# A change to a kernel

A Trainium2 kernel in raw Bass. Each change is traced through the code before it is run; then its result is given, and at the end why.

## The inputs

From the reference program:

~~~python
D_MODEL = 1024
BATCH = 1
SEQ = 512
DEPTH = 1
ATTN_HEADS = 8
ATTN_KV_HEADS = 2
HEAD_DIM = 64
ATTN_WIDTH = ATTN_HEADS * HEAD_DIM
WINDOW = 128
ATTN_BLOCK = 128
N_BUCKETS = 32
MAX_DISTANCE = 128
SSD_HEADS = 8
SSD_HEAD_DIM = 64
SSD_INNER = SSD_HEADS * SSD_HEAD_DIM
SSD_STATE = 128
SSD_GROUPS = 2
SSD_CONV = 4
SSD_CHUNK = 128
MIX_WIDTH = ATTN_WIDTH + SSD_INNER
PEER_HEADS = 8
N_KEYS = 128
N_EXPERTS = N_KEYS * N_KEYS
PEER_KEY_DIM = 256
PEER_HALF = PEER_KEY_DIM // 2
PEER_TOPK = 16
PEER_BLOCK = 128
EPS = 1e-6
KV_COLS = ATTN_KV_HEADS * HEAD_DIM
XBC_COLS = SSD_INNER + 2 * SSD_GROUPS * SSD_STATE
OFF_K = ATTN_WIDTH
OFF_V = OFF_K + KV_COLS
OFF_Z = OFF_V + KV_COLS
OFF_XBC = OFF_Z + SSD_INNER
OFF_DT = OFF_XBC + XBC_COLS
IN_COLS = OFF_DT + SSD_HEADS
kernel_name = 'hymba_swa_ssd_peer_block'
_drawn_inputs = setup_inputs
def setup_inputs(seed: int = 0) -> dict:
    key = jax.random.key(seed)
    ks = jax.random.split(key, 20)
    f32 = jnp.float32
    nrm = lambda k, shape, scale: (jax.random.normal(k, shape, f32) * scale)
    dt0 = jnp.exp(jax.random.uniform(ks[5], (DEPTH, SSD_HEADS), f32)
                  * (math.log(0.1) - math.log(0.001)) + math.log(0.001))
    return {
        'x': nrm(ks[0], (BATCH, SEQ, D_MODEL), 1.0),
        'norm_mix': 1.0 + nrm(ks[1], (DEPTH, D_MODEL), 0.05),
        'w_in': nrm(ks[2], (DEPTH, D_MODEL, IN_COLS), D_MODEL ** -0.5),
        'conv_w': nrm(ks[3], (DEPTH, SSD_CONV, XBC_COLS), SSD_CONV ** -0.5),
        'conv_b': nrm(ks[4], (DEPTH, XBC_COLS), 0.02),
        'dt_bias': dt0 + jnp.log(-jnp.expm1(-dt0)),
        'a_log': jnp.log(jax.random.uniform(ks[6], (DEPTH, SSD_HEADS), f32, 1.0, 16.0)),
        'd_skip': 1.0 + nrm(ks[7], (DEPTH, SSD_HEADS), 0.1),
        'ssd_norm_w': 1.0 + nrm(ks[8], (DEPTH, SSD_INNER), 0.05),
        'attn_sinks': nrm(ks[9], (DEPTH, ATTN_HEADS), 1.0),
        'w_out': nrm(ks[10], (DEPTH, MIX_WIDTH, D_MODEL), MIX_WIDTH ** -0.5),
        'rel_bias': nrm(ks[11], (N_BUCKETS, ATTN_HEADS), 0.5),
        'norm_ffn': 1.0 + nrm(ks[12], (DEPTH, D_MODEL), 0.05),
        'w_query': nrm(ks[13], (DEPTH, D_MODEL, PEER_HEADS * PEER_KEY_DIM), D_MODEL ** -0.5),
        'sub_keys1': nrm(ks[14], (DEPTH, N_KEYS, PEER_HALF), PEER_HALF ** -0.5),
        'sub_keys2': nrm(ks[15], (DEPTH, N_KEYS, PEER_HALF), PEER_HALF ** -0.5),
        'expert_down': nrm(ks[16], (DEPTH, N_EXPERTS, D_MODEL), D_MODEL ** -0.5),
        'expert_up': nrm(ks[17], (DEPTH, N_EXPERTS, D_MODEL), PEER_HEADS ** -0.5),
        'norm_final': 1.0 + nrm(ks[18], (D_MODEL,), 0.05),
    }
def setup_inputs(seed=0):
    import zlib
    import numpy as np
    out = dict(_drawn_inputs(seed))
    spreads = {}
    factors = {'attn_sinks': 3.907}
    for name, (base, spread) in spreads.items():
        noise = np.random.default_rng([zlib.crc32(name.encode()), seed]).standard_normal(out[name].shape)
        drawn = base * np.exp(spread * noise) if base else spread * noise
        out[name] = __import__('jax').numpy.asarray(drawn.astype(out[name].dtype))
    for name, factor in factors.items():
        out[name] = (out[name] * factor).astype(out[name].dtype)
    return out
~~~

## The kernel

This version passes the check below. Parts that the changes do not touch are left out, as marked.

~~~python
import math
from contextlib import ExitStack
import numpy as np
import concourse.bass as bass
from concourse import mybir
ALU = mybir.AluOpType
ACT = mybir.ActivationFunctionType
AX = mybir.AxisListType
F32 = mybir.dt.float32
I32 = mybir.dt.int32
U32 = mybir.dt.uint32
P = 128
D = 1024
KT = D // P
SEQ = 512
NT = SEQ // P
HEADS, KV_HEADS, HD = 8, 2, 64
WINDOW = 128
N_BUCKETS, MAX_DISTANCE = 32, 128
SH, SP, SN, SG = 8, 64, 128, 2
SR = SH // SG
CONV = 4
XBC = SH * SP + 2 * SG * SN
NXB = XBC // P
PH, NK, TOPK = 8, 128, 16
# ... lines 26 to 28 left out
NEG = -1e30
LOWEST = -3.0e38
LW = 3 * P
# ... lines 32 to 36 left out
def layer(nc, x, w_in_blocks, w_dt, norm_mix, conv_w, conv_b, dt_bias, a_log, d_skip, ssd_norm_w, sinks, w_out,
          rel_bias, bucket_line, norm_ffn, w_query, keys1_t, keys2_t, expert_down, expert_up, norm_final, out):
    line_dram = nc.dram_tensor("line_scratch", (P, HEADS * LW), F32, kind="Internal").ap()
    with ExitStack() as ctx:
        def sb(name, shape, dt=F32):
            return ctx.enter_context(nc.sbuf_tensor(name, shape, dt))
        SEMS = {}
        def sem(name):
            if name not in SEMS:
                SEMS[name] = ctx.enter_context(nc.semaphore(name))
            return SEMS[name]
        arena = sb("arena", [P, 24 * D])
        arena2 = sb("arena2", [P, 6 * D])
        wq = sb("wq", [P, KT, PH * 2 * P])
        h = sb("h", [P, NT, D])
        def slot(i, n=1, of=arena):
            return of[:, i * D:(i + n) * D]
# ... lines 54 to 60 left out
        v_sb = arena[:, 23 * D:23 * D + NT * P].rearrange("p (t c) -> p t c", t=NT)
        wo = slot(0, 8).rearrange("p (k c) -> p k c", k=KT)
        bias = slot(0, 2, arena2).rearrange("p (h k) -> p h k", h=HEADS)
# ... lines 64 to 70 stand in the diff
        xend = slot(10)[:, 0:512]
        bnat = slot(10)[:, 512:768]
        cbT = slot(10)[:, 768:1024]
        decay = slot(11).rearrange("p (g c) -> p g c", g=SG)
        mix = slot(12)
        mixT = slot(13).rearrange("p (k t) -> p k t", k=KT)
        y1 = arena[:, 23 * D + 512:24 * D]
# ... lines 78 to 80 left out
        xn2 = slot(16, 2).rearrange("p (b c) -> p b c", b=2)
        xn2T = slot(18).rearrange("p (k t) -> p k t", k=KT)
# ... lines 83 to 92 left out
        part = one[:, 704:736].rearrange("p (s k) -> p s k", s=2)
        pick = one[:, 736:752]
        score = slot(21, 2).rearrange("p (j n) -> p j n", j=2 * PH)
        hit = slot(23)[:, 0:512].rearrange("p (s k a) -> p s k a", s=2, k=TOPK)
# ... lines 97 to 102 stand in the diff
        gate = keep[:, 256:512].rearrange("p (b m) -> p b m", b=2)
# ... lines 104 to 110 stand in the diff
        wmix = sb("wmix", [P, KT])
        early = slot(2, 1, arena2)
        w_dt_sb = early[:, 0:64].rearrange("p (k c) -> p k c", k=KT)
        cw = early[:, 64:96].rearrange("p (w j) -> p w j", w=CONV)
        cb = early[:, 96:104]
        rb = sb("rb", [N_BUCKETS + 1, HEADS])
        hrow = sb("hrow", [P, 4, SH])
        ss = sb("ss", [P, 16])
        dtv = sb("dtv", [P, 8, NT * SH])
        sm = sb("sm", [P, 12, SH])
# ... lines 121 to 124 left out
        iota16 = keep[:, 856:872]
        iota16i = sb("iota16i", [P, TOPK], I32)
        inow = keep[:, 768:784].bitcast(I32).rearrange("p (b i) -> p b i", b=2)
        gnow, pre, gel = (keep[:, 784 + 16 * i:800 + 16 * i].rearrange("p (b i) -> p b i", b=2) for i in range(3))
        sq = sb("sq", [P, 8])
        actv = sb("actv", [P, 2, GROUP])
        ps = [ctx.enter_context(nc.psum_tensor(f"ps{i}", [P, 512], F32)) for i in range(8)]
        PT = (4, 7, 0, 1)
        block = ctx.enter_context(nc.Block())
        def link(eng, ins, name, count):
            count[name] = count.get(name, 0) + 1
            ins.then_inc(sem(name), 1)
            eng.wait_ge(sem(name), count[name])
        LOADS = {}
        def tile_steps(eng, t, iteration, middle=lambda t, n: None):
            with eng.Fori(0, 3) as r:
                iteration(t, r)
            middle(t + 1, 0)
            iteration(t, 3)
            middle(t + 1, 1)
            with eng.Fori(4, 6) as r:
                iteration(t, r)
            middle(t + 1, 2)
            iteration(t, 6)
            iteration(t, 7)
        @block.sync
        def _(sp):
            for t in range(NT):
                sp.dma_start(h[:, t, :], x[0, t * P:(t + 1) * P, :]).then_inc(sem(f"x_in{t}"), 16)
                if t == 0:
                    sp.dma_start(buckets, bucket_line).then_inc(sem("line_in"), 16)
                    sp.dma_start(rb[0:N_BUCKETS, :], rel_bias).then_inc(sem("line_in"), 16)
                    sp.dma_start(wmix[:], norm_mix).then_inc(sem("wmix_in"), 16)
            for b in range(NBLK):
                if b >= RING:
                    sp.wait_ge(sem("block_used"), b - RING + 1)
                sp.dma_start(ring[:, b % RING], w_in_blocks[b].rearrange("p (k c) -> p k c", k=KT)
                             ).then_inc(sem(f"ring{b % RING}"), 16)
                if b == 2:
                    sp.dma_start(cw, conv_w).then_inc(sem("conv_in"), 16)
                    sp.dma_start(cb, conv_b).then_inc(sem("conv_in"), 16)
                if b == 3:
                    sp.dma_start(w_dt_sb, w_dt.rearrange("p (k c) -> p k c", k=KT)).then_inc(sem("wdt_in"), 16)
# ... lines 168 to 183 stand in the diff
            sp.dma_start(w_fin, norm_final.to_broadcast([P, D])).then_inc(sem("wffn_in"), 16)
            for t in range(NT):
                sp.wait_ge(sem("final_ready"), t + 1)
                sp.dma_start(out[0, t * P:(t + 1) * P, :], xn2[:, t % 2, :]).then_inc(sem(f"stored{t}"), 16)
            for t in range(NT):
                sp.wait_ge(sem(f"stored{t}"), 16)
        @block.gpsimd
# ... lines 191 to 216 stand in the diff
                        gp.nop(nofuse=True)
# ... lines 218 to 229 stand in the diff
        @block.scalar
        def _(act):
            n = {}
            def copy(o, i, name="act_step", func=ACT.Copy, **kw):
                link(act, nc.scalar.activation(o, i, func, **kw), name, n)
# ... lines 235 to 242 stand in the diff
            for n_step, b in enumerate(STEPS):
                act.wait_ge(sem("step_ps"), n_step + 1)
                src = ps[n_step % 4]
                if b == DT:
# ... lines 247 to 254 stand in the diff
                    copy(v_sb, src[:].rearrange("p (t c) -> p t c", t=NT), "proj_out")
                else:
                    copy(zs[:, :, (b - B_Z) * P:(b - B_Z + 1) * P], src[:].rearrange("p (t c) -> p t c", t=NT),
                         "proj_out", ACT.Silu)
                if b == B_K + 3:
                    act.wait_ge(sem("conv_in"), 32)
                    for j in range(NXB):
                        act.wait_ge(sem("conv_done"), j + 1)
                        copy(xconv[:, j, :], xconv[:, j, :], "conv_act", ACT.Silu, bias=cb[:, j:j + 1])
                if b == B_V:
# ... lines 265 to 270 stand in the diff
                    act.wait_ge(sem("y_done"), c)
                copy(sm[:, 0, :], ps[7][:, 0:8], "acum_sb")
                copy(sm[:, 1, :], ps[7][:, 0:8], "decays", ACT.Exp)
                copy(sm[:, 2, :], ps[7][:, 8:16], "decays", ACT.Exp)
                act.wait_ge(sem("to_end"), c + 1)
                copy(sm[:, 3, :], sm[:, 4, :], "decays", ACT.Exp)
# ... lines 277 to 286 stand in the diff
                k0 = 0 if c else P
                for hh in range(HEADS):
                    copy(prob[:, hh, k0:], prob[:, hh, k0:], "prob_exp", ACT.Exp, bias=sm[:, 6, hh:hh + 1],
                         accum_out=sm[:, 8, hh:hh + 1])
                copy(sm[:, 9, :], sm[:, 7, :], "prob_exp", ACT.Exp)
                for b in range(4):
                    if c:
                        act.wait_ge(sem("pt_ps"), c + 1)
                        copy(probT[:, b, :], ps[PT[b]][:], "pt_sb")
                    else:
# ... lines 297 to 302 stand in the diff
            def score_keys(t, part):
# ... lines 304 to 325 stand in the diff
            def experts(t, r):
                q = t * PH + r
                if not (t == NT - 1 and isinstance(r, int) and r == PH - 1):
                    exp_gates(q + 1)
                for half in range(2):
                    g = 2 * q + half
                    act.wait_ge(sem("dots"), 8 * g + 16)
                    nc.scalar.activation(gel[:, half], pre[:, half], ACT.Gelu).then_inc(sem("gelu"), 1)
                    act.wait_ge(sem("act_ready"), g + 1)
                    for i in range(GROUP):
# ... lines 336 to 344 stand in the diff
                final = xn2[:, t % 2, :]
                copy(final[:, 0:512], ps[4 + 2 * (t % 2)][:], "fin_sq", ACT.Square, accum_out=ss[:, 12:13])
                copy(final[:, 512:], ps[5 + 2 * (t % 2)][:], "fin_sq", ACT.Square, accum_out=ss[:, 13:14])
        @block.vector
        def _(dve):
            n = {}
            v = nc.vector
            def go(ins, name="dve_step"):
                link(dve, ins, name, n)
            def rms(o, i, width, name):
                cols = o.shape[1]
                m, t = sq[:, 0:cols], sq[:, 4:4 + cols]
                go(v.tensor_scalar(m, i, 1.0 / width, EPS, ALU.mult, ALU.add))
                go(v.tensor_scalar(t.bitcast(I32), m.bitcast(I32), 1, None, ALU.logical_shift_right))
                go(v.tensor_scalar(o.bitcast(I32), t.bitcast(I32), -1.0, float(0x5f3759df), ALU.mult, ALU.add))
                for step in range(3):
                    go(v.tensor_tensor(t, o, m, ALU.mult))
                    go(v.tensor_tensor(t, t, o, ALU.mult))
                    go(v.tensor_scalar(t, t, -0.5, 1.5, ALU.mult, ALU.add))
                    go(v.tensor_tensor(o, o, t, ALU.mult), name if step == 2 else "dve_step")
# ... lines 365 to 372 stand in the diff
                for b in range(2):
                    go(v.tensor_tensor(xnT[:, 4 * b:4 * b + 4, t * P:(t + 1) * P],
                                       ps[2 * (t % 2) + b][:].rearrange("p (k t) -> p k t", k=4),
                                       wmix[:, 4 * b:4 * b + 4].unsqueeze(2).to_broadcast([P, 4, P]), ALU.mult), "xT_sb")
            dve.wait_ge(sem("conv_in"), 32)
            dve.wait_ge(sem("const"), LOADS["const"])
            dve.wait_ge(sem("line_out"), 16)
# ... lines 380 to 386 left out
            dve.wait_ge(sem("proj_out"), NXB + 1)
# ... lines 388 to 403 left out
            go(v.scalar_tensor_tensor(acc, acc, 2.0, s, ALU.mult, ALU.mult))
            go(v.scalar_tensor_tensor(dt, u, 0.0, acc, ALU.max, ALU.add))
            go(v.tensor_tensor(as4(a), as4(dt), br(1), ALU.mult))
# ... lines 407 to 412 stand in the diff
                return z.unsqueeze(2).to_broadcast([P, SH, SP])
            def add_projection(c):
# ... lines 415 to 425 stand in the diff
                for g in range(SG):
                    dve.wait_ge(sem("seg_ps"), SG * c + g + 1)
                    go(v.tensor_tensor(decay[:, g].rearrange("p (r l) -> p r l", r=SR),
                                       ps[2 + g][:].rearrange("p (r l) -> p r l", r=SR),
                                       sm[:, 0, SR * g:SR * g + SR].unsqueeze(2).to_broadcast([P, SR, P]),
                                       ALU.subtract), "seg_sb")
# ... lines 432 to 439 stand in the diff
                if c:
                    go(v.tensor_tensor(heads(y2), heads(ps[5][:]), per_head(sm[:, 1, :]), ALU.mult))
                    go(v.tensor_tensor(y1, y1, y2, ALU.add))
                    go(v.tensor_tensor(heads(state[:]), heads(state[:]), per_head(sm[:, 2, :]), ALU.mult))
                    go(v.tensor_tensor(state[:], state[:], ps[6][:], ALU.add), "state_ready")
                else:
# ... lines 446 to 453 stand in the diff
                    src = ps[b][:].rearrange("p (h k) -> p h k", h=2)
                    go(v.scalar_tensor_tensor(prob[:, 2 * b:2 * b + 2, k0:], src[:, :, k0:], float(HD) ** -0.5,
                                              bias[:, 2 * b:2 * b + 2, k0:], ALU.mult, ALU.add), "score_sb")
                go(v.tensor_reduce(sm[:, 10, :], prob[:, :, k0:], AX.X, ALU.max))
# ... lines 458 to 463 stand in the diff
                go(v.tensor_tensor(sm[:, 11, :], sm[:, 8, :], sm[:, 9, :], ALU.add))
# ... lines 465 to 481 stand in the diff
                v.max_index(where[:, 0:8], vals[:, 0:8], values)
                v.drain()
                v.match_replace(values, vals[:, 0:8], values, LOWEST)
                v.drain()
                v.max(vals[:, 8:16], values)
                v.drain()
                v.max_index(where[:, 8:16], vals[:, 8:16], values)
            def search_halves(r):
                v.drain()
                v.tensor_copy(pair.rearrange("p s n -> p (s n)"),
                              score.rearrange("p j n -> p (j n)")[:, bass.ds(r * 2 * NK, 2 * NK)])
                v.drain()
                for s_ in range(2):
                    top16(pair[:, s_, :], pval[:, s_, :], pidx[:, s_, :])
                v.drain()
                v.tensor_copy(pidf, pidx)
            def search_sums(r, b):
                v.tensor_tensor(sums.rearrange("p (a b) -> p a b", a=TOPK),
                                pval[:, 0, :].unsqueeze(2).to_broadcast([P, TOPK, TOPK]),
                                pval[:, 1, :].unsqueeze(1).to_broadcast([P, TOPK, TOPK]), ALU.add)
                v.drain()
                top16(sums, tval, tpos)
                v.drain()
                v.tensor_scalar(digit[:, 0, :], tpos, 4, None, ALU.logical_shift_right)
                v.tensor_scalar(digit[:, 1, :], tpos, 15, None, ALU.bitwise_and)
                v.drain()
                v.tensor_copy(digf, digit)
                v.drain()
                v.tensor_tensor(hit, digf.unsqueeze(3).to_broadcast([P, 2, TOPK, TOPK]),
                                iota16.unsqueeze(1).unsqueeze(1).to_broadcast([P, 2, TOPK, TOPK]), ALU.is_equal)
                v.drain()
                v.tensor_tensor(hit, hit, pidf.unsqueeze(2).to_broadcast([P, 2, TOPK, TOPK]), ALU.mult)
                v.drain()
                v.tensor_reduce(part, hit, AX.X, ALU.add)
# ... lines 516 to 522 stand in the diff
                v.reciprocal(gsum[:, 1:2], gsum[:, 0:1])
# ... lines 524 to 530 stand in the diff
                settle = (r + 1, t % 2) if not (late and r + 1 >= PH) else (r + 1 - PH, (t + 1) % 2)
                find = (r + 2, t % 2) if not (late and r + 2 >= PH) else (r + 2 - PH, (t + 1) % 2)
# ... lines 533 to 535 left out
                if late and r == PH - 2 and t + 1 < NT:
                    dve.wait_ge(sem("s_sb"), 4 * (t + 2))
                for half in range(2):
                    g = 2 * q + half
                    for i in range(GROUP):
                        dve.wait_ge(sem(f"down{i}"), 16 * g + 16)
                        v.tensor_tensor_reduce(down[:, i, :], down[:, i, :], xn2[:, t % 2, :], 1.0, 0.0,
                                               ALU.mult, ALU.add, pre[:, half, i:i + 1]).then_inc(sem("dots"), 1)
                    dve.wait_ge(sem("gelu"), g + 1)
                    dve.wait_ge(sem("gnow_ready"), g + 1)
                    v.tensor_tensor(actv[:, half], gel[:, half], gnow[:, half], ALU.mult
                                    ).then_inc(sem("act_ready"), 1)
                    if half == 0:
# ... lines 549 to 554 stand in the diff
            def finish(t):
                final = xn2[:, t % 2, :]
                acc = ps[4 + 2 * (t % 2)], ps[5 + 2 * (t % 2)]
                dve.wait_ge(sem("fin_sq"), 2 * t + 2)
                go(v.tensor_tensor(ss[:, 14:15], ss[:, 12:13], ss[:, 13:14], ALU.add))
                rms(ss[:, 15:16], ss[:, 14:15], D, "dve_step")
# ... lines 561 to 577 stand in the diff
            mm = nc.tensor.matmul
            pe.wait_ge(sem("const"), LOADS["const"])
            for t in range(NT):
# ... lines 581 to 583 left out
                for k in range(KT):
                    last = nc.tensor.transpose(ps[2 * (t % 2) + k // 4][:, (k % 4) * P:(k % 4 + 1) * P],
                                               xn[:, t % 2, k * P:(k + 1) * P], ident[:])
                last.then_inc(sem("xT_ps"), 1)
            pe.wait_ge(sem("xT_sb"), 2 * NT)
            for n_step, b in enumerate(STEPS):
                bank = ps[n_step % 4]
                if n_step >= 4:
                    pe.wait_ge(sem("proj_out"), n_step - 3)
                if b == DT:
                    pe.wait_ge(sem("wdt_in"), 16)
                    for t in range(NT):
                        for k in range(KT):
                            last = mm(bank[:, t * SH:(t + 1) * SH], xnT[:, k, t * P:(t + 1) * P], w_dt_sb[:, k, :],
                                      start=(k == 0), stop=(k == KT - 1))
                    last.then_inc(sem("step_ps"), 1)
# ... lines 600 to 602 left out
                if b < B_V:
                    for k in range(KT):
                        last = mm(bank[:], w[:, k, :], xnT[:, k, :], start=(k == 0), stop=(k == KT - 1))
                else:
                    for t in range(NT):
                        for k in range(KT):
                            last = mm(bank[:, t * P:(t + 1) * P], xnT[:, k, t * P:(t + 1) * P], w[:, k, :],
                                      start=(k == 0), stop=(k == KT - 1))
# ... lines 611 to 624 stand in the diff
            a = dtv[:, 7, :]
            def out_projection(c):
                pe.wait_ge(sem("mixT_sb"), 2 * c + 2)
                pe.wait_ge(sem("wo_in"), 16)
                for b in range(2):
                    for k in range(KT):
# ... lines 631 to 636 stand in the diff
                mm(ps[7][:, 0:8], tri[:], ac, start=True, stop=True)
                mm(ps[7][:, 8:16], ones[:], ac, start=True, stop=True).then_inc(sem("acum_ps"), 1)
# ... lines 639 to 642 left out
                for g in range(SG):
                    last = mm(ps[1][:, (2 + g) * P:(3 + g) * P], xconv[:, 4 + g, tc], xconv[:, 6 + g, tc],
                              start=True, stop=True)
                last.then_inc(sem("nat_ps"), 1)
                if c:
# ... lines 648 to 659 stand in the diff
                if c:
                    pe.wait_ge(sem("state_ready"), c)
# ... lines 662 to 668 left out
                pe.wait_ge(sem("lm_ready"), SG * (c + 1))
                for hh in range(SH):
                    last = mm(ps[4][:, hh * SP:(hh + 1) * SP], decay[:, hh // SR, (hh % SR) * P:(hh % SR + 1) * P],
                              xdt[:, hh * SP:(hh + 1) * SP], start=True, stop=True)
                last.then_inc(sem("y_ps"), 1)
                k0 = 0 if c else P
                for hh in range(HEADS):
                    half = slice(HD * (hh // 4), HD * (hh // 4) + HD)
                    last = mm(ps[hh // 2][:, (hh % 2) * 256 + k0:(hh % 2) * 256 + 256],
                              qkT[half, 1 + hh % 4, tc], qkT[half, 0, c * P - P + k0:(c + 1) * P], start=True, stop=True)
                last.then_inc(sem("score_ps"), 1)
                if c:
# ... lines 681 to 687 stand in the diff
                                                   prob[:, hh, kb * P:(kb + 1) * P], ident[:])
                last.then_inc(sem("pt_ps"), 1)
                pe.wait_ge(sem("pt_sb"), 4 * c + 4)
                for hh in range(HEADS):
                    for kb in range(0 if c else 1, 2):
                        i = (hh % 2) * 2 + kb
                        last = mm(ps[2][:, hh * HD:(hh + 1) * HD], probT[:, hh // 2, i * P:(i + 1) * P],
# ... lines 695 to 736 stand in the diff
                    g = t * (SLOTS // GROUP) + 2 * r + half
                    for i in range(GROUP):
                        pe.wait_ge(sem("diag"), 8 * g + i + 1)
                        pe.wait_ge(sem(f"up{i}"), 16 * g + 16)
# ... lines 741 to 748 stand in the diff
                elif t == 0:
                    pe.wait_ge(sem("h_mixed"), NT)
                for b in range(2):
                    mm(ps[4 + 2 * (t % 2) + b][:], ident[:], h[:, t, b * 512:(b + 1) * 512], start=True, stop=False,
                       skip_group_check=True)
# ... lines 754 to 808 left out
~~~

## The check

Each version is built for the chip and then run in the instruction-level simulator with its race detector on. The run must end, and the outputs must be finite and agree with the reference within bounds. A version can fail by a data race, a semaphore race, a deadlock, NaN or inf, wrong values, a read of memory that it has not written, or a refusal by the build. The simulator fills memory that was never written with NaN and refuses most reads of bytes that still belong to an earlier tile.

## Change 1, to the kernel above

~~~diff
--- before.py
+++ after.py
@@ -64,7 +64,7 @@
         prob = slot(2, 2, arena2).rearrange("p (h k) -> p h k", h=HEADS)
         probT = slot(4, 2, arena2).rearrange("p (b c) -> p b c", b=4)
         xn = slot(4, 2, arena2).rearrange("p (b c) -> p b c", b=2)
-        line = arena[:, 14 * D:14 * D + HEADS * LW].rearrange("p (h m) -> p h m", h=HEADS)
+        line = arena[0:HEADS, 14 * D:14 * D + LW]
         buckets = arena[0:N_BUCKETS + 1, 18 * D:18 * D + LW]
         xs = slot(9)[:, 0:512]
         xdt = slot(9)[:, 512:1024]
@@ -97,6 +97,7 @@
         qT = slot(0, 2, arena2).rearrange("p (j t) -> p j t", j=2 * PH)
         diag = slot(2, 1, arena2).rearrange("p (s c) -> p s c", s=GROUP)
         w_ffn = slot(3, 1, arena2)
+        early_w = slot(8)
         w_fin = slot(4, 1, arena2)
         keep = slot(5, 1, arena2)
         idx = keep[:, 0:256].bitcast(I32).rearrange("p (b m) -> p b m", b=2)
@@ -104,7 +105,6 @@
         keysT = keep[:, 512:768].rearrange("p (s n) -> p s n", s=2)
         ident = sb("ident", [P, P])
         tri = sb("tri", [P, P])
-        negm = sb("negm", [P, P])
         ones = sb("ones", [P, P])
         state = sb("state", [P, 512])
         wn = sb("wn", [P, 512])
@@ -168,16 +168,18 @@
                     for i, row in enumerate((dt_bias, a_log, d_skip, sinks)):
                         sp.dma_start(hrow[:, i, :], row.to_broadcast([P, SH])).then_inc(sem("rows_in"), 16)
                     sp.dma_start(wn[:], ssd_norm_w.to_broadcast([P, 512])).then_inc(sem("rows_in"), 16)
-                if b == 9:
-                    sp.wait_ge(sem("line_done"), HEADS)
-                    sp.dma_start(line_dram, line).then_inc(sem("line_out"), 16)
+                if b == 5:
+                    sp.wait_ge(sem("line_done"), 1)
+                    rows = bass.AP(line_dram.tensor, 0, [[LW, HEADS], [HEADS * LW, P], [1, LW]])
+                    sp.dma_start(rows, line.unsqueeze(1).to_broadcast([HEADS, P, LW])).then_inc(sem("line_out"), 16)
                     sp.wait_ge(sem("line_out"), 16)
                     skew = bass.AP(line_dram.tensor, P - 1, [[HEADS * LW - 1, P], [LW, HEADS], [1, 2 * P]])
                     sp.dma_start(bias, skew).then_inc(sem("bias_in"), 16)
             sp.wait_ge(sem("block_used"), NBLK)
             sp.dma_start(wo, w_out.rearrange("(k p) c -> p k c", p=P)).then_inc(sem("wo_in"), 16)
             sp.dma_start(wq[:], w_query.rearrange("(k p) c -> p k c", p=P)).then_inc(sem("wq_in"), 16)
-            sp.wait_ge(sem("h_mixed"), NT)
+            sp.dma_start(early_w, norm_ffn.to_broadcast([P, D])).then_inc(sem("early_w_in"), 16)
+            sp.wait_ge(sem("pv_ps"), NT)
             sp.dma_start(keysT[:, 0, :], keys1_t).then_inc(sem("wq_in"), 16)
             sp.dma_start(keysT[:, 1, :], keys2_t).then_inc(sem("wq_in"), 16)
             sp.dma_start(w_ffn, norm_ffn.to_broadcast([P, D])).then_inc(sem("wffn_in"), 16)
@@ -191,26 +193,22 @@
         def _(gp):
             n = {}
             link(gp, gp.memset(ones[:], 1.0), "const", n)
-            link(gp, gp.memset(negm[:], 0.0), "const", n)
             link(gp, gp.affine_select(out=ident[:], in_=ones[:], compare_op=ALU.is_equal, fill=0.0, base=0,
                                       pattern=[[-1, P]], channel_multiplier=1), "const", n)
             link(gp, gp.affine_select(out=tri[:], in_=ones[:], compare_op=ALU.is_ge, fill=0.0, base=0,
-                                      pattern=[[1, P]], channel_multiplier=-1), "const", n)
-            link(gp, gp.affine_select(out=negm[:], in_=negm[:], compare_op=ALU.is_ge, fill=NEG, base=0,
                                       pattern=[[1, P]], channel_multiplier=-1), "const", n)
             link(gp, gp.iota(iota16i[:], pattern=[[1, TOPK]], base=0, channel_multiplier=0), "const", n)
             for j in range(NXB):
                 link(gp, gp.memset(xraw[:, j, 0:PAD], 0.0), "const", n)
             LOADS["const"] = n["const"]
             def gather(t, r):
-                gp.wait_ge(sem("head_routed"), t * PH + r + 1)
+                gp.wait_ge(sem("routed"), t * PH + r + 1)
                 for half in range(2):
                     g = t * (SLOTS // GROUP) + 2 * r + half
                     part = bass.ds((2 * r + half) * GROUP, GROUP)
                     if half == 0:
                         gp.wait_ge(sem("up_free"), 8 * g + 1)
                     gp.tensor_copy(inow[:, half], idx[:, t % 2, part]).then_inc(sem("inow_ready"), 1)
-                    gp.tensor_copy(gnow[:, half], gate[:, t % 2, part]).then_inc(sem("gnow_ready"), 1)
                     gp.wait_ge(sem("inow_ready"), g + 1)
                     for i in range(GROUP):
                         gp.wait_ge(sem("dots"), 8 * g + i + 1)
@@ -218,12 +216,16 @@
                         gp.indirect_dma_start(down[:, i, :], None, expert_down,
                                               bass.IndirectOffsetOnAxis(ap=inow[:, half, i:i + 1], axis=0)
                                               ).then_inc(sem(f"down{i}"), 16)
+                    if half == 0:
+                        gp.wait_ge(sem("gated"), t * PH + r + 1)
+                    gp.tensor_copy(gnow[:, half], gate[:, t % 2, part]).then_inc(sem("gnow_ready"), 1)
                     for i in range(GROUP):
                         gp.wait_ge(sem("up_free"), 8 * g + i + 1)
                         gp.nop(nofuse=True)
                         gp.indirect_dma_start(up[:, i, :], None, expert_up,
                                               bass.IndirectOffsetOnAxis(ap=inow[:, half, i:i + 1], axis=0)
                                               ).then_inc(sem(f"up{i}"), 16)
+            gp.wait_ge(sem("wo_ps"), NT)
             for t in range(NT):
                 with gp.Fori(0, PH) as r:
                     gather(t, r)
@@ -235,8 +237,8 @@
             for t in range(NT):
                 act.wait_ge(sem(f"x_in{t}"), 16)
                 copy(slot(19), h[:, t, :], "sq_x", ACT.Square, accum_out=ss[:, t:t + 1])
-            act.wait_ge(sem("x_rms"), 1)
-            for t in range(NT):
+            for t in range(NT):
+                act.wait_ge(sem("x_rms"), t // 2 + 1)
                 if t >= 2:
                     act.wait_ge(sem("xT_ps"), t - 1)
                 copy(xn[:, t % 2, :], h[:, t, :], "xn_ready", scale=ss[:, 8 + t:9 + t])
@@ -247,8 +249,9 @@
                     copy(dtv[:, 0, :], src[:, 0:NT * SH], "proj_out")
                 elif b < NXB:
                     copy(xraw[:, b, PAD:], src[:], "proj_out")
-                    act.wait_ge(sem("line_ps"), b + 1)
-                    copy(line[:, b, :], ps[4 + b % 2][:, 0:LW], "line_done")
+                    if b == 0:
+                        act.wait_ge(sem("line_ps"), 1)
+                        copy(line, ps[4][0:HEADS, 0:LW], "line_done")
                 elif b < B_V:
                     copy(qkT[:, b - B_K, :], src[:], "proj_out")
                 elif b == B_V:
@@ -265,6 +268,16 @@
                     act.wait_ge(sem("dt_abs"), 1)
                     copy(dtv[:, 2, :], dtv[:, 1, :], "dt_exp", ACT.Exp, scale=-1.0)
                     copy(hrow[:, 1, :], hrow[:, 1, :], "dt_exp", ACT.Exp)
+            def transposed(t):
+                act.wait_ge(sem("xn2T_ps"), t + 1)
+                for b in range(2):
+                    copy(xn2T[:, 4 * b:4 * b + 4, :], ps[b][:].rearrange("p (k t) -> p k t", k=4), "xn2T_sb")
+            def queries(t, b):
+                act.wait_ge(sem("q_ps"), 4 * t + b + 1)
+                copy(qT[:, 4 * b:4 * b + 4, :], ps[2 + b % 2][:].rearrange("p (j t) -> p j t", j=4), "q_sb")
+            def scores(t, b):
+                act.wait_ge(sem("s_ps"), 4 * t + b + 1)
+                copy(score[:, 4 * b:4 * b + 4, :], ps[b % 2][:].rearrange("p (j t) -> p j t", j=4), "s_sb")
             for c in range(NT):
                 act.wait_ge(sem("acum_ps"), c + 1)
                 if c:
@@ -277,10 +290,13 @@
                 act.wait_ge(sem("nat_ps"), c + 1)
                 copy(xs, ps[0][:], "nat_sb")
                 copy(bnat, ps[1][:, 0:256], "nat_sb")
-                copy(cbT, ps[1][:, 256:512], "nat_sb")
                 for g in range(SG):
                     act.wait_ge(sem("seg_sb"), SG * c + g + 1)
                     copy(decay[:, g], decay[:, g], "seg_exp", ACT.Exp)
+                if c == NT - 1:
+                    act.wait_ge(sem("y_ps"), NT)
+                    act.wait_ge(sem("h_mixed"), 1)
+                    copy(xn2[:, 1, :], h[:, 0, :], "sq_h", ACT.Square, accum_out=ss[:, 4:5])
                 act.wait_ge(sem("neg_max"), c + 1)
                 if c:
                     act.wait_ge(sem("pt_ps"), c)
@@ -297,6 +313,8 @@
                         act.wait_ge(sem("pt_ps"), c + 1)
                         half = ps[PT[b]][:].rearrange("p (i q) -> p i q", i=4)[:, 1::2, :]
                         copy(probT[:, b, :].rearrange("p (i q) -> p i q", i=4)[:, 1::2, :], half, "pt_sb")
+                if c == NT - 1:
+                    transposed(0)
                 act.wait_ge(sem("mixT_ps"), c + 1)
                 for b in range(2):
                     copy(mixT[:, 4 * b:4 * b + 4, :], ps[3 + b][:].rearrange("p (k t) -> p k t", k=4), "mixT_sb")
@@ -304,22 +322,15 @@
                 if t == NT:
                     return
                 if part == 0:
-                    if t == 0:
-                        act.wait_ge(sem("h_mixed"), NT)
                     copy(wide, h[:, t, :], "sq_h", ACT.Square, accum_out=ss[:, 4 + t:5 + t])
-                    act.wait_ge(sem("xn2T_ps"), t + 1)
-                    for b in range(2):
-                        copy(xn2T[:, 4 * b:4 * b + 4, :], ps[b][:].rearrange("p (k t) -> p k t", k=4), "xn2T_sb")
+                    transposed(t)
                 if part < 2:
                     for b in range(2 * part, 2 * part + 2):
-                        act.wait_ge(sem("q_ps"), 4 * t + b + 1)
-                        copy(qT[:, 4 * b:4 * b + 4, :], ps[2 + b % 2][:].rearrange("p (j t) -> p j t", j=4), "q_sb")
+                        queries(t, b)
                 else:
-                    if t:
-                        act.wait_ge(sem("found"), t * PH)
+                    act.wait_ge(sem("found"), t * PH)
                     for b in range(4):
-                        act.wait_ge(sem("s_ps"), 4 * t + b + 1)
-                        copy(score[:, 4 * b:4 * b + 4, :], ps[b % 2][:].rearrange("p (j t) -> p j t", j=4), "s_sb")
+                        scores(t, b)
             def exp_gates(q):
                 act.wait_ge(sem("found"), q + 1)
                 nc.scalar.activation(eg, tdiff, ACT.Exp, accum_out=gsum[:, 0:1]).then_inc(sem("gate_exp"), 1)
@@ -336,9 +347,11 @@
                         act.wait_ge(sem("up_free"), 8 * g + i + 1)
                         nc.scalar.activation(diag[:, i, :], ident[:], ACT.Copy, scale=actv[:, half, i:i + 1]
                                              ).then_inc(sem("diag"), 1)
-            for part in range(3):
-                score_keys(0, part)
-            exp_gates(0)
+            for b in range(4):
+                queries(0, b)
+                scores(0, b)
+                if b == 1:
+                    exp_gates(0)
             for t in range(NT):
                 tile_steps(act, t, experts, score_keys)
                 act.wait_ge(sem("peer_done"), t + 1)
@@ -365,8 +378,9 @@
             v.memset(actv[:, 0], 0.0).then_inc(sem("dots"), 8)
             v.memset(actv[:, 1], 0.0).then_inc(sem("up_free"), 8)
             go(v.memset(rb[N_BUCKETS:N_BUCKETS + 1, :], 1.0), "rb_ones")
-            dve.wait_ge(sem("sq_x"), NT)
-            rms(ss[:, 8:12], ss[:, 0:4], D, "x_rms")
+            for half in (0, 2):
+                dve.wait_ge(sem("sq_x"), half + 2)
+                rms(ss[:, 8 + half:10 + half], ss[:, half:half + 2], D, "x_rms")
             for t in range(NT):
                 dve.wait_ge(sem("xT_ps"), t + 1)
                 dve.wait_ge(sem("wmix_in"), 16)
@@ -407,6 +421,7 @@
             go(v.tensor_scalar(a, a, -1.0, None, ALU.mult), "a_ready")
             dve.wait_ge(sem("conv_act"), NXB)
             dve.wait_ge(sem("bias_in"), 16)
+            dve.wait_ge(sem("early_w_in"), 16)
             def heads(z):
                 return z.rearrange("p (h c) -> p h c", h=SH)
             def per_head(z):
@@ -415,11 +430,22 @@
                 dve.wait_ge(sem("wo_ps"), c + 1)
                 go(v.tensor_tensor(h[:, c, 0:512], h[:, c, 0:512], ps[5][:], ALU.add))
                 go(v.tensor_tensor(h[:, c, 512:], h[:, c, 512:], ps[6][:], ALU.add), "h_mixed")
+            def norm_ffn_tile(t, weights):
+                dve.wait_ge(sem("sq_h"), t + 1)
+                rms(ss[:, 8 + t:9 + t], ss[:, 4 + t:5 + t], D, "dve_step")
+                if t >= 2:
+                    dve.wait_ge(sem(f"stored{t - 2}"), 16)
+                go(v.scalar_tensor_tensor(xn2[:, t % 2, :], h[:, t, :], ss[:, 8 + t:9 + t], weights, ALU.mult, ALU.mult),
+                   "xn2_ready")
             for c in range(NT):
                 dtc = dt[:, c * SH:(c + 1) * SH]
                 dve.wait_ge(sem("decays"), 3 * c + 2)
                 go(v.tensor_tensor(sm[:, 4, :], ps[7][:, 8:16], sm[:, 0, :], ALU.subtract), "to_end")
-                dve.wait_ge(sem("nat_sb"), 3 * c + 3)
+                dve.wait_ge(sem("nat_ps"), c + 1)
+                go(v.tensor_tensor(cbT.rearrange("p (g l) -> p g l", g=SG),
+                                   ps[1][:, 256:512].rearrange("p (g l) -> p g l", g=SG),
+                                   tri[:].unsqueeze(1).to_broadcast([P, SG, P]), ALU.mult))
+                dve.wait_ge(sem("nat_sb"), 2 * c + 2)
                 dve.wait_ge(sem("decays"), 3 * c + 3)
                 go(v.tensor_tensor(heads(xdt), heads(xs), per_head(dtc), ALU.mult), "xdt")
                 go(v.tensor_tensor(heads(xend), heads(xdt), per_head(sm[:, 3, :]), ALU.mult), "xend")
@@ -432,8 +458,8 @@
                 for g in range(SG):
                     dve.wait_ge(sem("seg_exp"), SG * c + g + 1)
                     dg = decay[:, g].rearrange("p (r l) -> p r l", r=SR)
-                    go(v.tensor_tensor(dg, dg, cbT[:, g * P:(g + 1) * P].unsqueeze(1).to_broadcast([P, SR, P]),
-                                       ALU.mult), "lm_ready")
+                    go(v.scalar_tensor_tensor(dg, dg, 1.0, cbT[:, g * P:(g + 1) * P].unsqueeze(1)
+                                              .to_broadcast([P, SR, P]), ALU.min, ALU.mult), "lm_ready")
                 dve.wait_ge(sem("y_ps"), c + 1)
                 go(v.tensor_tensor(heads(y1), heads(xs), per_head(hrow[:, 2, :]), ALU.mult))
                 go(v.tensor_tensor(y1, y1, ps[4][:], ALU.add))
@@ -446,8 +472,6 @@
                     go(v.tensor_copy(state[:], ps[6][:]), "state_ready")
                 go(v.tensor_tensor(y1, y1, zs[:, c, :], ALU.mult))
                 go(v.tensor_tensor_reduce(y2, y1, y1, 1.0, 0.0, ALU.mult, ALU.add, sm[:, 5, 0:1]))
-                rms(sm[:, 5, 1:2], sm[:, 5, 0:1], 512, "dve_step")
-                go(v.scalar_tensor_tensor(mix[:, 512:], y1, sm[:, 5, 1:2], wn[:], ALU.mult, ALU.mult), "y_done")
                 k0 = 0 if c else P
                 dve.wait_ge(sem("score_ps"), c + 1)
                 for b in range(4):
@@ -458,6 +482,10 @@
                 go(v.tensor_tensor(sm[:, 10, :], sm[:, 10, :], hrow[:, 3, :], ALU.max))
                 go(v.tensor_tensor(sm[:, 7, :], hrow[:, 3, :], sm[:, 10, :], ALU.subtract))
                 go(v.tensor_scalar(sm[:, 6, :], sm[:, 10, :], -1.0, None, ALU.mult), "neg_max")
+                rms(sm[:, 5, 1:2], sm[:, 5, 0:1], 512, "dve_step")
+                go(v.scalar_tensor_tensor(mix[:, 512:], y1, sm[:, 5, 1:2], wn[:], ALU.mult, ALU.mult), "y_done")
+                if c == NT - 1:
+                    norm_ffn_tile(0, early_w)
                 if c:
                     add_projection(c - 1)
                 dve.wait_ge(sem("prob_exp"), 9 * c + 9)
@@ -465,17 +493,6 @@
                 go(v.reciprocal(sm[:, 11, :], sm[:, 11, :]))
                 dve.wait_ge(sem("pv_ps"), c + 1)
                 go(v.tensor_tensor(heads(mix[:, 0:512]), heads(ps[2][:]), per_head(sm[:, 11, :]), ALU.mult), "mix_ready")
-            add_projection(NT - 1)
-            def norm_ffn_tile(t):
-                dve.wait_ge(sem("wffn_in"), 32)
-                dve.wait_ge(sem("sq_h"), t + 1)
-                rms(ss[:, 8 + t:9 + t], ss[:, 4 + t:5 + t], D, "dve_step")
-                if t >= 2:
-                    dve.wait_ge(sem(f"stored{t - 2}"), 16)
-                go(v.scalar_tensor_tensor(xn2[:, t % 2, :], h[:, t, :], ss[:, 8 + t:9 + t], w_ffn, ALU.mult, ALU.mult),
-                   "xn2_ready")
-                if t == 0:
-                    go(v.tensor_copy(iota16, iota16i[:]))
             def top16(values, vals, where):
                 v.max(vals[:, 0:8], values)
                 v.drain()
@@ -516,7 +533,7 @@
                 v.drain()
                 v.scalar_tensor_tensor(pick, part[:, 0, :], float(NK), part[:, 1, :], ALU.mult, ALU.add)
                 v.drain()
-                v.tensor_copy(idx[:, b, bass.ds(r * TOPK, TOPK)], pick)
+                v.tensor_copy(idx[:, b, bass.ds(r * TOPK, TOPK)], pick).then_inc(sem("routed"), 1)
                 v.tensor_scalar(tdiff, tval, tval[:, 0:1], None, ALU.subtract).then_inc(sem("found"), 1)
             def settle_gates(q, r, b):
                 dve.wait_ge(sem("gate_exp"), q + 1)
@@ -524,7 +541,7 @@
                 v.drain()
                 v.tensor_scalar(pick, eg, gsum[:, 1:2], None, ALU.mult)
                 v.drain()
-                v.tensor_copy(gate[:, b, bass.ds(r * TOPK, TOPK)], pick).then_inc(sem("head_routed"), 1)
+                v.tensor_copy(gate[:, b, bass.ds(r * TOPK, TOPK)], pick).then_inc(sem("gated"), 1)
             def experts(t, r):
                 q = t * PH + r
                 late = isinstance(r, int)
@@ -549,6 +566,8 @@
                         if settle:
                             settle_gates(q + 1, *settle)
                         if find:
+                            if t == 0:
+                                dve.wait_ge(sem("s_sb"), 4)
                             search_halves(find[0])
                     elif find:
                         search_sums(*find)
@@ -561,17 +580,21 @@
                 go(v.scalar_tensor_tensor(final[:, 0:512], acc[0][:], ss[:, 15:16], w_fin[:, 0:512], ALU.mult, ALU.mult))
                 go(v.scalar_tensor_tensor(final[:, 512:], acc[1][:], ss[:, 15:16], w_fin[:, 512:], ALU.mult, ALU.mult),
                    "final_ready")
-            norm_ffn_tile(0)
-            dve.wait_ge(sem("s_sb"), 4)
-            for q in range(2):
-                search_halves(q)
-                v.drain()
-                if q:
-                    settle_gates(0, 0, 0)
-                    v.drain()
-                search_sums(q, 0)
-            for t in range(NT):
-                tile_steps(dve, t, experts, lambda t, part: norm_ffn_tile(t) if part == 0 and t < NT else None)
+            dve.wait_ge(sem("wffn_in"), 32)
+            dve.wait_ge(sem("s_sb"), 1)
+            go(v.tensor_copy(iota16, iota16i[:]))
+            search_halves(0)
+            v.drain()
+            search_sums(0, 0)
+            add_projection(NT - 1)
+            search_halves(1)
+            v.drain()
+            settle_gates(0, 0, 0)
+            v.drain()
+            search_sums(1, 0)
+            dve.wait_ge(sem("wffn_in"), 32)
+            for t in range(NT):
+                tile_steps(dve, t, experts, lambda t, part: norm_ffn_tile(t, w_ffn) if part == 0 and t < NT else None)
                 finish(t)
         @block.tensor
         def _(pe):
@@ -611,14 +634,10 @@
                 last.then_inc(sem("step_ps"), 1)
                 pe.wait_ge(sem("step_ps"), n_step + 1)
                 pe.nop(nofuse=True).then_inc(sem("block_used"), 1)
-                if b < NXB:
-                    if b == 0:
-                        pe.wait_ge(sem("line_in"), 32)
-                        pe.wait_ge(sem("rb_ones"), 1)
-                    if b >= 2:
-                        pe.wait_ge(sem("line_done"), b - 1)
-                    mm(ps[4 + b % 2][:, 0:LW], rb[:, b:b + 1].to_broadcast([N_BUCKETS + 1, P]), buckets,
-                       start=True, stop=True).then_inc(sem("line_ps"), 1)
+                if b == 0:
+                    pe.wait_ge(sem("line_in"), 32)
+                    pe.wait_ge(sem("rb_ones"), 1)
+                    mm(ps[4][0:HEADS, 0:LW], rb[:], buckets, start=True, stop=True).then_inc(sem("line_ps"), 1)
             pe.wait_ge(sem("proj_out"), len(STEPS))
             pe.wait_ge(sem("conv_act"), NXB)
             pe.wait_ge(sem("a_ready"), 1)
@@ -631,6 +650,29 @@
                         last = mm(ps[5 + b][:], mixT[:, k, :], wo[:, k, b * 512:(b + 1) * 512], start=(k == 0),
                                   stop=(k == KT - 1))
                 last.then_inc(sem("wo_ps"), 1)
+            def transpose_normed(t):
+                pe.wait_ge(sem("xn2_ready"), t + 1)
+                for k in range(KT):
+                    last = nc.tensor.transpose(ps[k // 4][:, (k % 4) * P:(k % 4 + 1) * P],
+                                               xn2[:, t % 2, k * P:(k + 1) * P], ident[:])
+                last.then_inc(sem("xn2T_ps"), 1)
+            def queries(t, b):
+                if b >= 2:
+                    pe.wait_ge(sem("q_sb"), 4 * t + b - 1)
+                for j in range(4):
+                    for k in range(KT):
+                        col = (4 * b + j) * P
+                        last = mm(ps[2 + b % 2][:, j * P:(j + 1) * P], wq[:, k, col:col + P], xn2T[:, k, :],
+                                  start=(k == 0), stop=(k == KT - 1))
+                last.then_inc(sem("q_ps"), 1)
+            def scores(t, b):
+                pe.wait_ge(sem("q_sb"), 4 * t + b + 1)
+                if b >= 2:
+                    pe.wait_ge(sem("s_sb"), 4 * t + b - 1)
+                for j in range(4):
+                    last = mm(ps[b % 2][:, j * P:(j + 1) * P], qT[:, 4 * b + j, :], keysT[:, j % 2, :],
+                              start=True, stop=True)
+                last.then_inc(sem("s_ps"), 1)
             for c in range(NT):
                 tc = slice(c * P, (c + 1) * P)
                 ac = a[:, c * SH:(c + 1) * SH]
@@ -648,12 +690,9 @@
                     pe.wait_ge(sem("mixT_sb"), 2 * c)
                 for g in range(SG):
                     bank = ps[2 + g][:].rearrange("p (r l) -> p r l", r=SR)
-                    mm(bank, ident[:], negm[:].unsqueeze(1).to_broadcast([P, SR, P]), start=True, stop=False,
-                       skip_group_check=True)
                     for r in range(SR):
                         hh = g * SR + r
-                        last = mm(bank[:, r, :], ac[:, hh:hh + 1].to_broadcast([P, P]), tri[:], start=False,
-                                  stop=(r == SR - 1), skip_group_check=True)
+                        last = mm(bank[:, r, :], ac[:, hh:hh + 1].to_broadcast([P, P]), tri[:], start=True, stop=True)
                     last.then_inc(sem("seg_ps"), 1)
                 if c >= 2:
                     pe.wait_ge(sem("h_mixed"), c - 1)
@@ -681,7 +720,6 @@
                     pe.wait_ge(sem("state_ready"), c + 1)
                     out_projection(c - 1)
                 pe.wait_ge(sem("prob_exp"), 9 * c + 9)
-                pe.wait_ge(sem("y_done"), c + 1)
                 for hh in range(HEADS):
                     for kb in range(0 if c else 1, 2):
                         last = nc.tensor.transpose(ps[PT[hh // 2]][:, ((hh % 2) * 2 + kb) * P:((hh % 2) * 2 + kb + 1) * P],
@@ -695,42 +733,25 @@
                                   v_sb[:, c - 1 + kb, (hh // 4) * HD:(hh // 4 + 1) * HD], start=(kb == 0 or c == 0),
                                   stop=(kb == 1))
                 last.then_inc(sem("pv_ps"), 1)
+                if c == NT - 1:
+                    transpose_normed(0)
                 pe.wait_ge(sem("mix_ready"), c + 1)
                 for k in range(KT):
                     last = nc.tensor.transpose(ps[3 + k // 4][:, (k % 4) * P:(k % 4 + 1) * P], mix[:, k * P:(k + 1) * P],
                                                ident[:])
                 last.then_inc(sem("mixT_ps"), 1)
-            out_projection(NT - 1)
             def score_keys(t, part):
                 if t == NT:
                     return
                 if part == 0:
-                    pe.wait_ge(sem("xn2_ready"), t + 1)
-                    for k in range(KT):
-                        last = nc.tensor.transpose(ps[k // 4][:, (k % 4) * P:(k % 4 + 1) * P],
-                                                   xn2[:, t % 2, k * P:(k + 1) * P], ident[:])
-                    last.then_inc(sem("xn2T_ps"), 1)
+                    transpose_normed(t)
                     pe.wait_ge(sem("xn2T_sb"), 2 * t + 2)
-                    pe.wait_ge(sem("wq_in"), 48)
                 if part < 2:
                     for b in range(2 * part, 2 * part + 2):
-                        if b >= 2:
-                            pe.wait_ge(sem("q_sb"), 4 * t + b - 1)
-                        for j in range(4):
-                            for k in range(KT):
-                                col = (4 * b + j) * P
-                                last = mm(ps[2 + b % 2][:, j * P:(j + 1) * P], wq[:, k, col:col + P], xn2T[:, k, :],
-                                          start=(k == 0), stop=(k == KT - 1))
-                        last.then_inc(sem("q_ps"), 1)
+                        queries(t, b)
                 else:
                     for b in range(4):
-                        pe.wait_ge(sem("q_sb"), 4 * t + b + 1)
-                        if b >= 2:
-                            pe.wait_ge(sem("s_sb"), 4 * t + b - 1)
-                        for j in range(4):
-                            last = mm(ps[b % 2][:, j * P:(j + 1) * P], qT[:, 4 * b + j, :], keysT[:, j % 2, :],
-                                      start=True, stop=True)
-                        last.then_inc(sem("s_ps"), 1)
+                        scores(t, b)
             def experts(t, r):
                 acc = ps[4 + 2 * (t % 2)], ps[5 + 2 * (t % 2)]
                 for half in range(2):
@@ -741,8 +762,14 @@
                         mm(acc[0][:], diag[:, i, :], up[:, i, 0:512], start=False, stop=False, skip_group_check=True)
                         mm(acc[1][:], diag[:, i, :], up[:, i, 512:], start=False, stop=False,
                            skip_group_check=True).then_inc(sem("up_free"), 1)
-            for part in range(3):
-                score_keys(0, part)
+            pe.wait_ge(sem("xn2T_sb"), 2)
+            pe.wait_ge(sem("wq_in"), 48)
+            queries(0, 0)
+            scores(0, 0)
+            out_projection(NT - 1)
+            for b in range(1, 4):
+                queries(0, b)
+                scores(0, b)
             for t in range(NT):
                 if t >= 2:
                     pe.wait_ge(sem("final_ready"), t - 1)
~~~

### Trace

1. Hunks in order.
 - `line` shrinks to 8 partitions × LW; `early_w = slot(8)` is new; `negm` goes.
 - SP: line broadcast store at `b == 5`, `early_w` load, later loads gated by `pv_ps` instead of `h_mixed`.
 - Pool: `head_routed` becomes `routed` and `gated`; `gnow` copy moves; `wo_ps` NT wait added.
 - ACT: `x_rms` in two halves, one line copy, no `cbT` copy, early `sq_h` into `xn2[:, 1, :]`, `transposed/queries/scores` interleaved.
 - DVE: split rms, `cbT` masked from ps[1], `ALU.min`, norm of y moved, `norm_ffn_tile(0, early_w)` in c=3, new start of the search.
 - PE: one line matmul, no mask matmul, no `y_done` wait, `transpose_normed(0)` in c=3, `out_projection(3)` after `scores(0, 0)`.

2. Line path. `mm(ps[4][0:HEADS, 0:LW], rb[:], buckets)` has K=33, M=8, N=384, which fits one bank. ACT copies it to partitions 0..7. The DRAM AP puts (h, p, m) at h·384 + p·3072 + m; `skew` reads p·3071 + 127 + h·384 + k, the same row layout as before. The source keeps partitions in dim 0 with a zero step in the middle, and a repeated source is allowed. `line_out` reaches 16 before the skew load is issued. `line_done` 1 comes from step b==0. The order of STEPS is left out, so nothing more is claimed about `b == 5`.

3. RMS halves. Each `rms` call increments `x_rms` once. ACT waits for 1,1,2,2 at t=0..3. Columns 8:10 and 10:12 match.

4. `early_w` in slot 8: written after `block_used` NBLK, read by DVE behind `early_w_in` 16. The layout of `ring`, `xnT` and `xraw` is left out, so an overlap cannot be shown.

5. SP gate. After `pv_ps` 4, PE has finished reading `prob` (slots 2,3) and `probT` (4,5) of arena2. `w_ffn`, `w_fin` and `keysT` land there. DVE touches `iota16` only behind `wffn_in` 32. That holds.

6. Segment decay. The bank now holds acum[l] without a mask, so for l<s the exponent is positive. With dt near 0.1 and a near 16 the sum over 128 steps may exceed 88, so can inf spoil the result? `ALU.min` with 1.0 turns inf into 1, and `cbT` is zero there since `tri` is 1 only for l≥s. The product is 0, not NaN. An intermediate inf in `decay` is possible for some heads; the check speaks of finite outputs. Results agree for l≥s, where the exponent is ≤0. Four single matmuls with `start=True` in one bank accumulate nothing, so clearing bits does no harm.

7. `cbT` source. PE fills ps[1]: columns 0:256 and 256:512, then `nat_ps`. ACT: `act.wait_ge(sem("nat_ps"), c + 1)`, `copy(xs, ps[0][:])`, `copy(bnat, ps[1][:, 0:256])`. DVE: `dve.wait_ge(sem("nat_ps"), c + 1)`, then reads `ps[1][:, 256:512]`. What orders these two reads? For c=0 both queues pass at `nat_ps` 1. DVE's last wait on ACT was `decays` 2, before ACT's ps[1] read. DVE waits for `nat_sb` 2c+2 only after its read. ACT next waits for `seg_sb`, after its `bnat` copy. No edge runs either way. The same holds at c=1 (`nat_ps` 2) and c=3 (`nat_ps` 4).

8. Does it matter that both are reads in disjoint columns? The Trainium skill's page "PSUM — Partial Sum Buffer" says that ScalarE and VectorE on one bank and quadrant at once collide, reads against reads and disjoint columns included, with a hardware error and mostly wrong data. Both operands span all four quadrants of ps[1]. By estimate the `xs` copy of 512 columns lets the DVE read of 256 finish first, but that is timing, not order. The neighbouring ps[7] is handled otherwise: DVE waits `decays` 3c+2, the last ACT read of ps[7], although its data operand needs only `acum_sb`. Before the change only ACT read ps[1] here.

9. Reuse of ps[1]: score matmuls come after `lm_ready`, which follows both `cbT` and `nat_sb`. No write races there.

10. Dropped `y_done` wait on PE. Transposes write ps[4], 7, 0, 1 after `prob_exp` 9c+9. This needs `neg_max`, which follows DVE's reads of ps[4], ps[5], ps[6] and the score banks. `mix_ready` follows `y_done` on DVE. Ordered.

11. Tile 0 at c=3. ACT writes `xn2[:, 1, :]` after `y_ps` 4, so PE's chunk operands are spent. `h_mixed` 1 was met in c=1. DVE takes `sq_h` 1, writes `xn2[:, 0]`, sends `xn2_ready` 1. PE transposes into ps[0], ps[1] after `pt_sb` 16; ACT drains them before waiting for `mixT_ps` 4. PE has the same order, so no cycle.

12. Tail. PE `queries(0,0)` writes ps[2] after `mix_ready` 4 and `scores(0,0)` writes ps[0] after `xn2T_sb` 2. ACT's `s_sb` 1 frees DVE: columns 0..3 of `score` cover heads 0 and 1. `found` 1 frees `exp_gates(0)`. PE's `out_projection(3)` needs `mixT_sb` 8, already sent, and DVE's `add_projection(3)` needs `wo_ps` 4. ps[3] in `queries(0,1)` was drained by `mixT_sb`. Head 2 waits `s_sb` 4. ACT's reads of h[:, 1..3] follow `found` 2, after `add_projection(3)`. No deadlock appears.

13. Pool. `routed` follows the `idx` copy, `gated` the gate copy; each counts once per head. `gnow[:, 0]` is rewritten behind `up_free` 8g+1, which implies the prior `act_ready`. The gathers wait `wo_ps` 4, so `wo` and `mixT` are spent.

14. Weighing. Values, counts and handshakes hold in the printed lines. The intermediate inf of step 6 is possible and is neutralised before use. The unordered ACT and DVE accesses to ps[1] in every chunk are the one fault found, met in chunk 0. Whether the detector reports two ordinarily spaced reads of one bank leaves real doubt. The forecast is a PSUM bank conflict on ps[1], with a pass as the close alternative.

Verdict before the run: it fails with a data race (chance of passing: 46 in 100).

### Result

The version failed with a data race.

~~~text
PsumBankConflict: PSUM bank conflict (core 0): Activation READ(ps1) and the earlier DVE READ(ps1) both use PSUM bank 1, partitions 0-31, and nothing orders them: the earlier instruction is DVE instruction #103 and engine Activation is only synchronized with DVE instructions through #102.
Prior Instruction I-3136 : DVE TensorTensor wait:S[nat_ps]>=1 out=[dt.float32@arena_set+11008:[[24576, 128], [1, 256]]] in=[dt.float32@ps1_set+256:[[512, 128], [1, 256]], dt.float32@tri_set:[[128, 128], [0, 2], [1, 128]]] op=AluOpType.mult  update:S[dve_step]++1
Current Instruction I-1281 : ACT Activation wait:S[nat_sb]>=1 out=[dt.float32@arena_set+10752:[[24576, 128], [1, 256]]] in=[dt.float32@ps1_set:[[512, 128], [1, 256]], 0, 1, 0] func=ActivationFunctionType.Copy  update:S[nat_sb]++1
~~~

## Trying a fix

Steps 7 and 8 found this fault. DVE instruction #103 (I-3136) is the `cbT` multiply on `ps1_set+256`; Activation I-1281 is the `bnat` copy from `ps1_set`. ACT is synchronized only through DVE #102. DVE must wait for `nat_sb` 2c+2 first; no other printed bank shows this slip.

~~~diff
--- before.py
+++ after.py
@@ -442,9 +442,8 @@
                 dve.wait_ge(sem("decays"), 3 * c + 2)
                 go(v.tensor_tensor(sm[:, 4, :], ps[7][:, 8:16], sm[:, 0, :], ALU.subtract), "to_end")
-                dve.wait_ge(sem("nat_ps"), c + 1)
+                dve.wait_ge(sem("nat_sb"), 2 * c + 2)
                 go(v.tensor_tensor(cbT.rearrange("p (g l) -> p g l", g=SG),
                                    ps[1][:, 256:512].rearrange("p (g l) -> p g l", g=SG),
                                    tri[:].unsqueeze(1).to_broadcast([P, SG, P]), ALU.mult))
-                dve.wait_ge(sem("nat_sb"), 2 * c + 2)
                 dve.wait_ge(sem("decays"), 3 * c + 3)
                 go(v.tensor_tensor(heads(xdt), heads(xs), per_head(dtc), ALU.mult), "xdt")
~~~

`nat_sb` reaches 2c+2 only after ACT finished both copies, which themselves follow `nat_ps` c+1, so the PE writes and the ACT read of `ps[1]` both precede the multiply. Of what DVE sends in this chunk, ACT needs only `to_end` before its two copies, and that is sent earlier, so no cycle arises. Later use of `ps[1]` follows `lm_ready`. The main risk is a fault that the early stop in chunk 0 hid, likely an overlap of `early_w` or the early `xn2` write with a left-out layout. Chance of passing: 77 in 100.

The patched version produced NaN or inf.

~~~text
NonfiniteError: dt.float32@arena_set+11264:[[24576, 128], [1, 512]]_acted has 2508 nonfinite elements, 3.826904296875%
~~~

### A second try, on top of the first

The run shows that the first fault is gone: no bank conflict is reported, and another fault that it hid now shows. Column 11264 of `arena` is 11·1024, so the 512 columns are `decay[:, 0]`, the output of the `seg_exp` activation. Without the `negm` matmul, `ps[2 + g]` minus `sm[:, 0]` is acum[l] − acum[s] for every pair. For l < s it is positive, and `ACT.Exp` overflows in 2508 of 65536 elements. `ALU.min` with 1.0 and the masked `cbT` act only afterwards, while the check refuses the activation's output. Deleting the mask matmul set this off. A repair must bound the exponent before `seg_exp`. Clamping it at zero on DVE leaves l ≥ s unchanged and keeps the mask matmul removed. The one line serves both groups.

~~~diff
--- before.py
+++ after.py
@@ -454,5 +454,6 @@
                                        ps[2 + g][:].rearrange("p (r l) -> p r l", r=SR),
                                        sm[:, 0, SR * g:SR * g + SR].unsqueeze(2).to_broadcast([P, SR, P]),
-                                       ALU.subtract), "seg_sb")
+                                       ALU.subtract))
+                    go(v.tensor_scalar(decay[:, g], decay[:, g], 0.0, None, ALU.min), "seg_sb")
                 for g in range(SG):
                     dve.wait_ge(sem("seg_exp"), SG * c + g + 1)
~~~

Every exponent is now at most 0, so `seg_exp` stays within 0 and 1, and zeros of `cbT` still remove l < s. `seg_sb` rises once per group as before, now from the clamp; the subtraction is ordered before it by `dve_step`. The clamp works in place in SBUF and touches no bank. What remains is a later fault in the tail or in left-out storage that both earlier stops hid. Chance of passing: 78 in 100.

The patched version passed the check.

The last run confirms both mends together; it was not run on a chip. The patch cures both faults: the race by the moved wait, the nonfinite output by the clamp. It gives up the overlap of the `cbT` multiply with ACT's two copies, and leaves `ALU.min` with 1.0 redundant. An ACT wait on the multiply before `bnat` would also order the reads. The first try's guess at left-out layout was wrong: the hidden fault was step 6's inf. By the arithmetic of step 6, `ALU.min` and the zeros of `cbT` would still have removed that inf from the product, so the clamp removes the intermediate value that the check refuses; no run showed a wrong final value from it.

## Why change 1 failed

The race is decided by a rule of the Trainium skill's page "PSUM — Partial Sum Buffer": two engines on one bank and quadrant need an order, reads against reads included. Before the change ACT alone read `ps[1]` here, its queue keeping its copies in order.

The second fault has its own rule: the check tests the activation's own output, so a later clamp or a zero factor comes too late for an inf. Before the change the `negm` matmul added -1e30 for l < s, and `Exp` gave 0 there.

On a chip an overlap raises `PSUM_COLLISION` and mostly corrupts the reads, by that page. Whether the longer `xs` copy would keep them apart is not run.

The trace in hindsight. The forecast of a data race on `ps[1]` was right. Step 7 decided it, and step 8 supplied the read-against-read rule. The first result settles step 14's doubt whether the detector reports such reads.

Step 6 foresaw an inf in `decay` but let it pass because `ALU.min` and the masked `cbT` remove it and "the check speaks of finite outputs". The run of the first try refutes that reading: the output of the `Exp` activation itself has to be finite. Step 14 repeats the error in "neutralised before use". With the race mended, the change would still have failed. The patched version bounds the exponent at 0 before `Exp`.

Step 8's idea that the `xs` copy lets the DVE read finish first is an estimate, not run. Steps 2 and 4 rightly leave open what the unseen order of `STEPS` and the unseen layout decide. Step 11's "PE's chunk operands are spent" also leans on arena layouts not printed, and as worded it is too wide: after `y_ps` PE still reads `qkT` for the scores and `v_sb` for the weighted values.

To carry over. When a read of a PSUM bank moves from one engine to another while the first may still read any columns of that bank in the same quadrant, look for a semaphore that orders the two reads; a shared wait on the producer, such as `nat_ps`, orders neither. When a mask moves from before an `Exp` to after it, bound the exponent first wherever it could overflow, since this check counts an inf in the activation's own output.
